# A change to a kernel

A Trainium2 kernel in Tile. Each change is traced through the code before it is run; then its result is given, and at the end why.

## The inputs

From the reference program:

~~~python
D_MODEL = 1024
BATCH = 1
SEQ = 256
DEPTH = 2
HEAD_DIM = 64
N_HEADS_A = 4
N_HEADS_B = 4
N_HEADS_C = 4
N_HEADS_D = 4
N_KV_D = 2
DIFF_DIM = HEAD_DIM // 2
IDX_HEADS = 8
IDX_DIM = 64
TOPK_MAX = 256
WINDOW = 128
BLOCK = 128
D_FF = 4 * D_MODEL
D_PLE = 256
ROPE_THETA = 10000.0
EPS = 1e-6
NEG_INF = -1e30
MIX_WIDTH = (N_HEADS_A + N_HEADS_B + N_HEADS_C + N_HEADS_D) * HEAD_DIM
SPLIT_WIDTHS = (
    N_HEADS_A * HEAD_DIM, N_HEADS_A * HEAD_DIM, N_HEADS_A * HEAD_DIM,
    IDX_HEADS * IDX_DIM, IDX_DIM, IDX_HEADS,
    N_HEADS_B * HEAD_DIM, N_HEADS_B * HEAD_DIM, N_HEADS_B * HEAD_DIM,
    N_HEADS_B,
    N_HEADS_C * HEAD_DIM, N_HEADS_C * HEAD_DIM, N_HEADS_C * HEAD_DIM,
    N_HEADS_D * HEAD_DIM, N_KV_D * HEAD_DIM, N_KV_D * HEAD_DIM,
)
D_IN = sum(SPLIT_WIDTHS)
ATTN_GROUPS = ((128, 1), (512, 4), (2048, 16))
N_GROUPS = len(ATTN_GROUPS)
HEADS_PER_GROUP = 6
N_ATTN_HEADS = N_GROUPS * HEADS_PER_GROUP
ATTN_WIDTH = N_ATTN_HEADS * HEAD_DIM
def setup_inputs(seed=0):
    out = dict(first_inputs(seed))
    for name, value in second_inputs(seed + 1).items():
        if name != "x":
            out[name + "_2"] = value
    return out
def setup_inputs(seed=0):
    import zlib
    import numpy as np
    out = dict(_drawn_inputs(seed))
    spreads = {}
    factors = {'lambda_q2': 5.467,
     'diff_subln': 2.851,
     'norm_pre_mlp': 2.765,
     'norm_post_mlp': 2.983,
     'rel_bias_2': 8.0,
     'b_in_2': 8.0,
     'sinks': 4.735}
    for name, (base, spread) in spreads.items():
        noise = np.random.default_rng([zlib.crc32(name.encode()), seed]).standard_normal(out[name].shape)
        drawn = base * np.exp(spread * noise) if base else spread * noise
        out[name] = __import__('jax').numpy.asarray(drawn.astype(out[name].dtype))
    for name, factor in factors.items():
        out[name] = (out[name] * factor).astype(out[name].dtype)
    return out
~~~

## The kernel

This version passes the check below. Parts that the changes do not touch are left out, as marked.

~~~python
import math
from contextlib import ExitStack, nullcontext
import numpy as np
import concourse.bass as bass
import concourse.tile as tile
from concourse import mybir
from concourse._compat import with_exitstack
F32 = mybir.dt.float32
F32R = mybir.dt.float32r
I32 = mybir.dt.int32
AF = mybir.ActivationFunctionType
ALU = mybir.AluOpType
AX = mybir.AxisListType
P = 128
D = 1024
S = 256
DEPTH = 2
NT = S // P
KT = D // P
# ... lines 20 to 108 left out
class Net:
    def __init__(self, ctx, tc, a, out):
# ... lines 111 to 114 left out
        self.keep = pool("keep", 1)
# ... lines 116 to 118 left out
        self.side = []
# ... lines 120 to 122 left out
        self.ident = self.keep.tile([P, P], F32, name="ident")
        self.mhalf = self.keep.tile([P, 4], F32, name="mhalf")
        self.nc.gpsimd.memset(self.mhalf, -0.5)
        self.band = {}
        for rows in (64, 32):
            m = self.band[rows] = self.keep.tile([P, P // rows], F32, name=f"band{rows}")
# ... lines 129 to 131 left out
        self.X = [self.keep.tile([P, D], F32, name=f"x{t}") for t in range(NT)]
    def push(self, gen):
        self.side.append(gen)
    def tick(self, n=1, active=2):
        for _ in range(n):
            for gen in self.side[:active]:
                if next(gen, self) is self:
                    self.side.remove(gen)
# ... lines 140 to 156 left out
    def until(self, *gens):
        while any(g in self.side for g in gens):
            self.tick()
    def drain(self):
        while self.side:
# ... lines 162 to 164 left out
    def load_const(self, key, queue=None):
        src = self.a[key]
        t = self.const.tile(list(src.shape), F32, name="c_" + key, tag="c_" + key)
# ... lines 168 to 190 left out
    def transpose_in(self, src, parts, t, n, k0=0):
        nc = self.nc
        ps = self.bank()
        for j in range(n):
            nc.tensor.transpose(ps[:, j * P:(j + 1) * P], src[:, j * P:(j + 1) * P], self.ident)
        hi, lo, _ = parts[k0 // 4]
        v = ps[:, :n * P].rearrange("p (k c) -> p k c", k=n)
        k0 %= 4
        self.split(v, hi[:, k0:k0 + n, t * P:(t + 1) * P], lo[:, k0:k0 + n, t * P:(t + 1) * P])
# ... lines 200 to 204 left out
    def mm_tok(self, ps, parts, t, kts, get, start=True, stop=True, kbase=0):
# ... lines 206 to 213 left out
    def mm_pair(self, pss, parts, t, kts, get, start=True, stop=True, kbase=0, apart=0):
        nc = self.nc
        sl = slice(t * P, (t + 1) * P)
        kts = list(kts)
        n0 = len(kts) - apart
        steps = [(*m, (0, 1)) for m in self.terms(kts[:n0], start)]
        steps += [(*m, (j,)) for j in range(2) for m in self.terms(kts[n0:], False)]
        end = [max(n for n, step in enumerate(steps) if j in step[3]) for j in range(2)]
        for n, (kt, x, w, js) in enumerate(steps):
            for j in js:
                ins = nc.tensor.matmul(pss[j], self.part(parts, kt)[x][:, sl], get(kt + kbase)[w][:, j * 512:(j + 1) * 512],
                                       start=start and n == 0, stop=stop and n == end[j])
                self.order(ins, n == j == 0)
            if n % 6 == 5:
                self.tick()
        return ins
    def mm_rows(self, pss, parts, get, nk=KT, start=True, first=None, left=3):
# ... lines 231 to 233 left out
        for j, (t, a, b) in enumerate(segs):
            if b > a:
                end = b == nk
                self.mm_pair(pss[t], parts, t, range(a, b), get, start and a == 0, end, apart=2 if end else 0)
# ... lines 238 to 240 left out
    def mm_dim(self, ps, parts, kts, get, c, start=True, stop=True, kbase=0, **kw):
# ... lines 242 to 263 left out
    def both(self, dst, ps, b=None):
# ... lines 265 to 282 left out
        ps = self.bank()
# ... lines 284 to 288 left out
        ps = self.bank()
# ... lines 290 to 320 left out
    def pv(self, t, pr, v, nh, done):
# ... lines 322 to 330 left out
        yield
# ... lines 332 to 405 left out
    def attend(self, t, qT, kT, v, vhead, add, dst, sink=None):
        sm = self.small.tile([P, 4], F32, name="sm", tag="sm")
        nm = self.small.tile([P, 4], F32, name="nm", tag="nm")
        pr = self.soft(t, lambda h: qT[t][:, h % 2, h // 2, :], lambda h: kT[:, h // 2, :(t + 1) * P], add, 0.125, 4,
                       sm, nm, sink)
        yield
        yield from self.pv(t, pr, lambda kb, h: v[kb][:, vhead(h) * 64:vhead(h) * 64 + 64], 4,
                           lambda po: self.finish(po, sm, dst))
    def index(self, t, iqT, ikT, iw, out):
# ... lines 415 to 419 left out
        for u in range(4):
# ... lines 421 to 432 left out
            yield
        mx = self.small.tile([P, 8], F32, name="top", tag="top")
        for r in range(TOPK // 8):
            nc.vector.max(mx, score[:, :nk])
            nc.vector.match_replace(score[:, :nk], mx, score[:, :nk], GONE)
            if r % 2 == 1:
                yield
# ... lines 440 to 442 left out
    def chain(self, *gens):
        for g in gens:
            yield from g
    def differ(self, i, t, qT, kT, v, mix):
# ... lines 447 to 450 left out
        yield
        df = wk.tile([P, 4, nk], F32, name="df", tag=f"df{t}")
        for u in range(2):
# ... lines 454 to 457 left out
            yield
# ... lines 459 to 466 left out
        yield
        def norm(po):
            o = wk.tile([P, 4, 64], F32, name="oc", tag="sc")
            sq = wk.tile([P, 4, 64], F32, name="ocs", tag="sc")
            p4 = po.rearrange("p (h e) -> p h e", h=4)
            nc.scalar.activation(o, p4, AF.Copy)
            nc.scalar.activation(sq, p4, AF.Square)
            v4 = self.small.tile([P, 4], F32, name="v4", tag="v4")
            nc.vector.tensor_reduce(v4, sq, axis=AX.X, op=ALU.add)
            r4 = self.rsqrt(v4, 1.0 / 64, EPS)
            nc.vector.tensor_tensor(o, o, r4[:, :, None].to_broadcast([P, 4, 64]), op=ALU.mult)
            nc.vector.tensor_tensor(mix[:, 512:768].rearrange("p (h e) -> p h e", h=4), o,
                                    self.subln[:, i, None, :].to_broadcast([P, 4, 64]), op=ALU.mult)
        yield from self.pv(t, df, lambda kb, h: v[kb][:, h * 64:h * 64 + 64], 4, norm)
    def layer1(self, i, xT):
        nc, a, wk, X = self.nc, self.a, self.wk, self.X
        w_in = a["w_in"][i]
        rstd = [None] * NT
        self.csr, self.snr = {64: [], 32: []}, {64: [], 32: []}
        def scale(t):
            rstd[t] = self.rsqrt(self.total(self.ssq[t]), 1.0 / D, EPS)
            for d in (64, 32):
                for src, dst in ((self.cs, self.csr), (self.sn, self.snr)):
                    m = wk.tile([P, d], F32, name=f"cr{d}", tag=f"cr{d}")
                    nc.vector.tensor_scalar(m, src[d][:, t, :], rstd[t], None, op0=ALU.mult)
                    dst[d].append(m)
        if i == 0:
            self.late += [lambda: scale(0), lambda: scale(1), self.constants]
        else:
            scale(0)
            self.late.append(lambda: scale(1))
        def proj(c0, n, get=None):
            get = get or self.w.cols(w_in, c0, n)
            res = []
            for t in range(NT):
                ps = self.bank(self.acc)[:, :n]
                n0 = 6 if self.early else KT
                self.mm_tok(ps, xT, t, range(n0), get, stop=n0 == KT)
                self.flush()
                if n0 < KT:
                    self.mm_tok(ps, xT, t, range(n0, KT), get, start=False)
                self.early = False
                res.append(ps)
            return res
        def keep(tag, ps, n, t):
            o = wk.tile([P, 256], F32, name=tag, tag=tag)[:, :n]
            nc.scalar.activation(o, ps, AF.Copy, scale=rstd[t])
            return o
        def roped(tag, pss, n, d):
            res = []
            for t in range(NT):
                o = wk.tile([P, 512 if n == 512 else 256], F32, name=tag, tag=tag)[:, :n]
                self.rope(o, pss[t], d, t)
                res.append(o)
            return res
        def q_alone(q, rows=64):
            qT = [wk.tile([P, 2, 2, P], F32, name="qT", tag="qT") for _ in range(64 // rows)]
            self.tr_alone(lambda r: qT[r // 2][:, r % 2], q, 2, rows)
            return qT
        def qT_kT(q, k):
            kT = wk.tile([P, 2, S], F32, name="kT", tag="kT")
            qT = []
            for t in range(NT):
                if q:
                    qT += q_alone(q[t])
                self.tr_heads(kT, k[t], t, 2)
            return qT, kT
        mix = [wk.tile([P, D], F32, name="mix", tag="mix") for _ in range(NT)]
        each = lambda f: [f(t) for t in range(NT)]
        ps = proj(768, 512, self.first if i == 0 else None)
        iq = roped("w2", ps, 512, 64)
        iqT = [wk.tile([P, 4, S], F32, name="iqT", tag="w4") for _ in range(2)]
        for t in range(NT):
            self.tr_alone(lambda r: iqT[r][:, :, t * P:(t + 1) * P], iq[t], 4)
        ps = proj(1280, 328, self.second if i == 0 else None)
        ik = roped("rq", [p[:, :64] for p in ps], 64, 64)
        ikT = wk.tile([P, 1, S], F32, name="ikT", tag="ikT")
        iw, bq = [], []
        for t in range(NT):
            ik2 = wk.tile([P, 2, 64], F32, name="ik2", tag="rq")
            nc.vector.tensor_copy(ik2, ik[t][:, None, :].to_broadcast([P, 2, 64]))
            self.tr_heads(ikT, ik2.rearrange("p a b -> p (a b)"), t, 1)
            o = self.small.tile([P, 8], F32, name="iw", tag="iw")
            nc.vector.tensor_scalar(o, ps[t][:, 64:72], rstd[t], 8 ** -0.5 * 64 ** -0.5, op0=ALU.mult, op1=ALU.mult)
            iw.append(o)
            bq.append(keep("bq", ps[t][:, 72:328], 256, t))
        sel = [None] * NT
        for t in range(NT):
            self.push(self.index(t, iqT, ikT, iw[t], sel))
# ... lines 556 to 571 stand in the diff
            z = self.small.tile([P, 4], F32, name="bz", tag="bz")
            e = self.small.tile([P, 4], F32, name="be", tag="be")
            o = self.small.tile([P, 4], F32, name="nlf", tag="nlf")
            nc.vector.scalar_tensor_tensor(z, ps[t][:, :4], rstd[t], self.bfor[:, i, :], op0=ALU.mult, op1=ALU.add)
            nc.vector.scalar_tensor_tensor(e, z, -1.0, z, op0=ALU.mult, op1=ALU.min)
            nc.scalar.activation(e, e, AF.Exp)
            nc.scalar.activation(e, e, AF.Ln, bias=1.0)
            nc.vector.tensor_scalar(z, z, 0.0, None, op0=ALU.min)
            nc.vector.tensor_tensor(o, e, z, op=ALU.subtract)
            nlf.append(o)
        cq = roped("rq", [p[:, 4:260] for p in ps], 256, 32)
        ps = proj(1608, 512)
        bk = each(lambda t: keep("bk", ps[t][:, :256], 256, t))
        vb = each(lambda t: keep("v", ps[t][:, 256:], 256, t))
        qTb, kTb = qT_kT(bq, bk)
        def att_b():
            pc = self.bank()
            nc.tensor.matmul(pc[:, 0:4], self.upper[:, :P], nlf[0], start=True, stop=True)
            nc.tensor.matmul(pc[:, 4:8], self.upper[:, P:], nlf[0], start=True, stop=False)
            nc.tensor.matmul(pc[:, 4:8], self.upper[:, :P], nlf[1], start=False, stop=True)
            ncum = self.small.tile([P, 2, 4], F32, name="ncum", tag="ncum")
            nc.vector.tensor_copy(ncum, pc[:, :8].rearrange("p (t h) -> p t h", t=2))
            dec = [wk.tile([P, 4, (t + 1) * P], F32, name="dec", tag=f"df{t}") for t in range(NT)]
            for h in range(4):
                if h % 2 == 0:
                    pr = self.bank()
                o = pr[:, (h % 2) * S:(h % 2 + 1) * S]
                nc.tensor.matmul(o, nlf[0][:, h:h + 1].to_broadcast([P, P]), self.upper, start=True, stop=False,
                                 skip_group_check=True)
                nc.tensor.matmul(o[:, P:], nlf[1][:, h:h + 1].to_broadcast([P, P]), self.upper[:, :P], start=False,
                                 stop=True, skip_group_check=True)
                for t in range(NT):
                    nk = (t + 1) * P
                    nc.vector.scalar_tensor_tensor(dec[t][:, h, :], o[:, :nk], ncum[:, t, h:h + 1],
                                                   self.causal[:, S - nk:], op0=ALU.subtract, op1=ALU.add)
                if h == 1:
                    yield
            yield
            for t in range(NT):
                yield from self.attend(t, qTb, kTb, vb, lambda h: h, lambda h: dec[t][:, h, :], mix[t][:, 256:512])
                yield
                if t == 0:
                    self.transpose_in(mix[t][:, :512], mT, t, 4)
# ... lines 615 to 620 stand in the diff
        _, kTc = qT_kT(None, ck)
        gen_c = [self.differ(i, t, lambda t: q_alone(cq[t], 32), kTc, vc, mix[t]) for t in range(NT)]
        for gen in gen_c:
            self.push(gen)
        ps = proj(2892, 512)
        dq = roped("rq", [p[:, :256] for p in ps], 256, 64)
        dk = roped("rk", [p[:, 256:384] for p in ps], 128, 64)
        vd = each(lambda t: keep("v", ps[t][:, 384:], 128, t))
        dk2 = []
        for t in range(NT):
            o = wk.tile([P, 2, 2, 64], F32, name="dk2", tag="rk")
            nc.vector.tensor_copy(o, dk[t].rearrange("p (g e) -> p g e", g=2)[:, :, None, :].to_broadcast([P, 2, 2, 64]))
            dk2.append(o.rearrange("p g a e -> p (g a e)"))
        self.until(gen_a, gen_b)
        get = self.w.rows(a["w_out"][i], 0, KT)
        pss = [[self.bank(self.acc) for _ in range(2)] for _ in range(NT)]
        m = self.mm_pair(pss[0], mT, 0, range(1), get, stop=False)
        with self.after([m]):
            qTd, kTd = qT_kT(dq, dk2)
        def att_d(t):
            yield from self.attend(t, qTd, kTd, vd, lambda h: h // 2, lambda h: self.window[:, S - (t + 1) * P:],
                                   mix[t][:, 768:1024], self.sink[:, i, :])
        gen_d = [att_d(t) for t in range(NT)]
        for gen in gen_d:
            self.push(gen)
        gmlp = self.row(a["norm_pre_mlp"][i])
# ... lines 647 to 658 stand in the diff
            o = wk.tile([P, D], F32, name="xg", tag="mix")
            nc.vector.tensor_tensor(o, X[t], gmlp, op=ALU.mult)
            xg.append(o)
        gain(0)
        hT = self.new_parts(KT)
        def norm(t):
            ss = self.square_sum(pss[t])
            u = wk.tile([P, D], F32, name="u", tag="w4")
            for j in range(2):
                sl = slice(j * 512, (j + 1) * 512)
                nc.vector.tensor_tensor(u[:, sl], pss[t][j], gboth[:, sl], op=ALU.mult)
            r = self.rsqrt(self.total(ss), 1.0 / D, EPS)
            for j in range(2):
                sl = slice(j * 512, (j + 1) * 512)
                nc.vector.scalar_tensor_tensor(xg[t][:, sl], u[:, sl], r, xg[t][:, sl], op0=ALU.mult, op1=ALU.add)
                self.transpose_in(xg[t][:, sl], hT, t, 4, 4 * j)
            us[t], rs[t] = u, r
        def update(t):
            u = us[t]
            for j in range(2):
                sl = slice(j * 512, (j + 1) * 512)
                self.pin(nc.vector.scalar_tensor_tensor(u[:, sl], pss[t][j], rs[t], gpost[:, sl], op0=ALU.mult,
# ... lines 681 to 691 stand in the diff
        self.late += [lambda: norm(1), lambda: ahead()]
        NG = D_FF // 512
        first = []
        def ahead():
            self.w.pinned = True
            first.append(self.w.load(a["w_mlp_up"][i], 0, 4, 512, 512))
            self.w.pinned = False
        def up(f):
            if f == 1:
                rest = self.w.load(a["w_mlp_up"][i], 4, 4, 512, 512)
                get = lambda kt: (rest if kt >= 4 else first[0])(kt)
            else:
                get = self.w.cols(a["w_mlp_up"][i], f * 512, 512)
            rT = self.new_parts(4)
            if f == 0:
                ps = [self.bank() for _ in range(NT)]
                def relu2(t):
                    r = wk.tile([P, 512], F32, name="rlu", tag="w2")
                    nc.scalar.activation(r, ps[t], AF.Relu)
                    self.pin(nc.vector.tensor_tensor(r, ps[t], r, op=ALU.mult))
                    self.transpose_in(r, rT, t, 4)
                for t in range(NT):
                    self.mm_tok(ps[t], hT, t, range(KT), get)
                    self.flush()
                relu2(0)
                self.late += [lambda: relu2(1), lambda: update(0), lambda: update(1)]
                return rT
            hi, lo, _ = rT[0]
            for c in (0, 2):
                r = wk.tile([P, 2, S], F32, name="rlu", tag="w2")
                for e in range(2):
                    ps = self.wide()
                    self.mm_wide(ps, hT, range(KT), get, (c + e) * P)
                    self.flush()
                    self.both(r[:, e], ps)
                rf = r.rearrange("p e c -> p (e c)")
                nc.vector.scalar_tensor_tensor(rf, rf, 0.0, rf, op0=ALU.max, op1=ALU.mult)
                self.split(r, hi[:, c:c + 2, :], lo[:, c:c + 2, :])
            return rT
        pin = wk.tile([P, NT, D_PLE], F32, name="pin", tag="w2")
        self.pin(nc.gpsimd.dma_start(pin, a["p"][i, 0].rearrange("(t p) d -> p t d", p=P)))
        prev = up(0)
        gpost_mlp = self.row(a["norm_post_mlp"][i])
        accs = [[self.bank(self.acc) for _ in range(2)] for _ in range(NT)]
        for f in range(NG - 2):
            cur = up(f + 1)
            get = self.w.rows(a["w_mlp_down"][i], f * 4, 4)
            for t in range(NT):
                self.mm_pair(accs[t], prev, t, range(4), get, start=f == 0, stop=False, kbase=f * 4)
            prev = cur
            self.strict = True
            if f == 0:
                pT = self.new_parts(2)
                for t in range(NT):
                    self.transpose_in(pin[:, t, :], pT, t, 2)
            if f == 1 and i == 0:
                self.push(self.setup2())
            if f == 2:
                ssq = [self.square_sum([X[t][:, :512], X[t][:, 512:]], True) for t in range(NT)]
        cur = up(NG - 1)
        get = self.w.rows(a["w_mlp_down"][i], 4 * NG - 8, 8)
        xT = self.new_parts(KT)
        def norm_mlp(t):
            rr = self.small.tile([P, 2], F32, name="rr", tag="rr")
            nc.vector.tensor_scalar(rr[:, 0:1], self.total(ssq[t]), 1.0 / D, EPS, op0=ALU.mult, op1=ALU.add)
            nc.vector.reciprocal(rr[:, 0:1], rr[:, 0:1])
            nc.vector.scalar_tensor_tensor(rr[:, 1:2], rr[:, 0:1], 1.0 / D, rr[:, 0:1], op0=ALU.mult, op1=ALU.mult)
            ss = self.square_sum(accs[t])
            u = wk.tile([P, D], F32, name="u", tag="w4")
            for j in range(2):
                sl = slice(j * 512, (j + 1) * 512)
                nc.vector.scalar_tensor_tensor(u[:, sl], accs[t][j], rr[:, 0:1], gpost_mlp[:, sl], op0=ALU.mult,
                                               op1=ALU.mult)
            r = self.rsqrt(self.total(ss), rr[:, 1:2], EPS)
            for j in range(2):
                sl = slice(j * 512, (j + 1) * 512)
                z = nc.vector.scalar_tensor_tensor(X[t][:, sl], u[:, sl], r, X[t][:, sl], op0=ALU.mult, op1=ALU.add)
                self.transpose_in(X[t][:, sl], xT, t, 4, 4 * j)
            return z
        z0 = []
# ... lines 772 to 776 left out
        pp = [wk.tile([P, D], F32, name="pp", tag="mix") for _ in range(NT)]
        for t in range(NT):
            ps = [self.bank() for _ in range(2)]
            self.mm_pair(ps, pT, t, range(2), gp)
            for j in range(2):
                nc.scalar.activation(pp[t][:, j * 512:(j + 1) * 512], ps[j], AF.Copy)
        get = self.w.rows(a["w_ple_gate"][i], 0, KT)
# ... lines 784 to 787 left out
        pss = [[self.bank(self.acc) for _ in range(2)] for _ in range(NT)]
# ... lines 789 to 796 left out
        def gated(t):
            for j in range(2):
                sl = slice(j * 512, (j + 1) * 512)
                s = wk.tile([P, 512], F32, name="sg", tag="w2")
                nc.scalar.activation(s, pss[t][j], AF.Sigmoid)
# ... lines 802 to 810 left out
        self.mm_rows(pss, xT, get, first=lambda: gated(0), left=2)
        self.late.append(lambda: gated(1))
        return nT
    def begin(self):
# ... lines 815 to 819 left out
        pos_i = self.wk.tile([NT, P], I32, name="pos_i", tag="rq")
# ... lines 821 to 843 left out
        pos_f = self.wk.tile([NT, P], F32, name="pos_f", tag="rk")
        nc.vector.tensor_copy(pos_f, pos_i)
        ps = self.bank()
# ... lines 847 to 883 left out
    def block1(self, depth=DEPTH):
        b = dict(w2=5, w4=3, sc=4, rq=4, rk=4, bq=2, bk=2, v=5, cr64=4, cr32=4, qT=5, kT=2, mix=2, ikT=1, pt=2,
# ... lines 886 to 892 left out
    def setup2(self):
# ... lines 894 to 904 left out
        yield
        for g in range(N_GROUPS):
            yield
# ... lines 908 to 911 left out
        yield
# ... lines 913 to 918 left out
        for j, ps in enumerate(halves):
# ... lines 920 to 933 left out
    def window_heads(self, g, t, h0, nh, qT, kT, v, tab, og, sm, nm):
# ... lines 935 to 938 left out
        yield
        yield from self.pv(t, pr, lambda kb, h: v[kb][:, (h0 + h) * 64:(h0 + h + 1) * 64], nh,
                           lambda po: self.nc.vector.tensor_copy(og[:, hs, :], po.rearrange("p (h e) -> p h e", h=nh)))
    def mix_groups(self, t, og, sm, nm, yT):
# ... lines 943 to 962 left out
        yield
        self.transpose_in(og[0].rearrange("p h e -> p (h e)"), yT, t, 3)
    def layer2(self, l, xT):
# ... lines 966 to 971 left out
        ps = self.bank()
# ... lines 973 to 992 left out
        for g in range(N_GROUPS):
# ... lines 994 to 1003 left out
            for t in range(NT):
# ... lines 1005 to 1007 left out
                o = wk.tile([P, 512], F32, name="va", tag="v")[:, :384]
# ... lines 1009 to 1014 left out
            for t in range(NT):
                og[g][t] = wk.tile([P, 6, 64], F32, name="og", tag="og")
                for h0, nh in ((0, 4), (4, 2)):
                    self.push(self.window_heads(g, t, h0, nh, qT, kT, v, tab, og[g][t], sms[t], nms[t]))
        yT = self.new_parts(3)
        for t in range(NT):
            self.push(self.mix_groups(t, [og[g][t] for g in range(N_GROUPS)], sms[t], nms[t], yT))
        R = [dict() for _ in range(RET_HEADS)]
        cs, sn = self.retcs[:, 0, :], self.retcs[:, 1, :]
        def ret_qk(h):
# ... lines 1025 to 1029 left out
            for key, c0 in (("q", QR), ("k", KR)):
# ... lines 1031 to 1044 left out
                r[key] = o
# ... lines 1046 to 1131 left out
        mT = self.new_parts(KT)
        wap = a["w_attn_proj_2"][l]
        for c2 in range(4):
# ... lines 1135 to 1148 left out
            hi, lo, _ = mT[c2 // 2]
# ... lines 1150 to 1156 left out
        get = self.w.rows(a["w_out_2"][l], 0, KT)
        pss = [[self.bank(self.acc) for _ in range(2)] for _ in range(NT)]
        hT = self.new_parts(KT)
        z = []
        def ln1(t):
            with self.after(z):
                z.append(self.layer_norm(t, pss[t], g1, b1, lambda j: self.transpose_in(
                    X[t][:, j * 512:(j + 1) * 512], hT, t, 4, 4 * j)))
        self.mm_rows(pss, mT, get, first=lambda: ln1(0))
        self.late.append(lambda: ln1(1))
        starts = list(range(0, D_FF_2, 512))
        def ff(f0):
# ... lines 1169 to 1172 left out
            if f0 == 0:
                gets = load(0, n)
                self.behind(z[0], *self.made(6))
                pss = [[self.bank() for _ in range(2)] for _ in range(NT)]
                for t, j, k0, k1 in ((0, 0, 0, 8), (0, 1, 0, 4), (1, 0, 0, 8), (0, 1, 4, 8), (1, 1, 0, 8)):
                    self.mm_tok(pss[t][j], hT, t, range(k0, k1), gets[j], k0 == 0, k1 == 8)
                    if j == 1:
                        self.flush()
                def silu(t):
                    s = wk.tile([P, 512], F32, name="fs", tag="yr")
                    nc.scalar.activation(s, pss[t][0], AF.Silu)
                    nc.vector.tensor_tensor(s, s, pss[t][1], op=ALU.mult)
# ... lines 1185 to 1206 left out
        for n, f0 in enumerate(starts[:-2]):
            cur = ff(starts[n + 1])
            get = self.w.rows(wd, 4 * n, 4)
            for t in range(NT):
                self.mm_pair(accs[t], prev, t, range(4), get, start=n == 0, stop=False, kbase=4 * n)
# ... lines 1212 to 1215 left out
        get = self.w.rows(wd, k0, nk)
# ... lines 1217 to 1265 left out
def kernel(**inputs):
# ... lines 1267 to 1269 left out
    from concourse import mybir as _mybir
    from concourse.bass_utils import run_bass_kernel_spmd as _run
# ... lines 1272 to 1287 left out
~~~

## The check

Each version is built for the chip and then run in the instruction-level simulator with its race detector on. The run must end, and the outputs must be finite and agree with the reference within bounds. A version can fail by a data race, a semaphore race, a deadlock, NaN or inf, wrong values, a read of memory that it has not written, or a refusal by the build. The simulator fills memory that was never written with NaN and refuses most reads of bytes that still belong to an earlier tile. Tile gives a tile its slot at its first write; tiles of one tag take their slots in the order in which the code first writes them, while other ready work may be reordered; a deadlock over slots is found when the kernel is built.

## Change 1, to the kernel above

~~~diff
--- before.py
+++ after.py
@@ -556,16 +556,6 @@
         if i == 0:
             self.setup1b()
         self.pin(nc.scalar.preload_act_table_set("natural_log_exp_and_others"))
-        ps = proj(0, 512)
-        q = roped("rq", [p[:, :256] for p in ps], 256, 64)
-        k = roped("rk", [p[:, 256:] for p in ps], 256, 64)
-        qTa, kTa = qT_kT(q, k)
-        ps = proj(512, 256)
-        va = each(lambda t: keep("v", ps[t], 256, t))
-        def att_a(t):
-            yield from self.attend(t, qTa, kTa, va, lambda h: h, lambda h: sel[t][:, :(t + 1) * P], mix[t][:, 0:256])
-        gen_a = self.chain(*each(att_a))
-        self.push(gen_a)
         ps = proj(2120, 260)
         nlf = []
         for t in range(NT):
@@ -615,6 +605,16 @@
         mT = self.new_parts(KT)
         gen_b = att_b()
         self.push(gen_b)
+        ps = proj(0, 512)
+        q = roped("rq", [p[:, :256] for p in ps], 256, 64)
+        k = roped("rk", [p[:, 256:] for p in ps], 256, 64)
+        qTa, kTa = qT_kT(q, k)
+        ps = proj(512, 256)
+        va = each(lambda t: keep("v", ps[t], 256, t))
+        def att_a(t):
+            yield from self.attend(t, qTa, kTa, va, lambda h: h, lambda h: sel[t][:, :(t + 1) * P], mix[t][:, 0:256])
+        gen_a = self.chain(*each(att_a))
+        self.push(gen_a)
         ps = proj(2380, 512)
         ck = roped("rk", [p[:, :256] for p in ps], 256, 32)
         vc = each(lambda t: keep("v", ps[t][:, 256:], 256, t))
@@ -647,12 +647,15 @@
         gboth = self.row(a["norm_post_mix"][i])
         self.pin(nc.vector.tensor_tensor(gboth, gboth, gmlp, op=ALU.mult))
         self.transpose_in(mix[1][:, :512], mT, 1, 4)
-        self.side.sort(key=lambda gen: gen in (gen_c[1], gen_d[1]))
         self.mm_pair(pss[0], mT, 0, range(1, 4), get, start=False, stop=False)
-        self.until(gen_c[0], gen_d[0])
-        self.transpose_in(mix[0][:, 512:], mT, 0, 4, 4)
+        self.mm_pair(pss[1], mT, 1, range(2), get, stop=False)
+        self.until(*gen_c)
+        for t in range(NT):
+            self.transpose_in(mix[t][:, 512:768], mT, t, 2, 4)
         self.mm_pair(pss[0], mT, 0, range(4, 6), get, start=False, stop=False)
-        self.mm_pair(pss[1], mT, 1, range(2), get, stop=False)
+        self.mm_pair(pss[1], mT, 1, range(2, 4), get, start=False, stop=False)
+        self.until(gen_d[0])
+        self.transpose_in(mix[0][:, 768:], mT, 0, 2, 6)
         self.mm_pair(pss[0], mT, 0, range(6, 8), get, start=False, apart=2)
         xg = []
         def gain(t):
@@ -681,11 +684,10 @@
                                                         op1=ALU.mult))
             self.pin(nc.vector.tensor_tensor(X[t], X[t], u, op=ALU.add))
         us, rs = [None] * NT, [None] * NT
-        self.mm_pair(pss[1], mT, 1, range(2, 4), get, start=False, stop=False)
+        norm(0)
+        self.mm_pair(pss[1], mT, 1, range(4, 6), get, start=False, stop=False)
         self.drain()
-        self.transpose_in(mix[1][:, 512:], mT, 1, 4, 4)
-        self.mm_pair(pss[1], mT, 1, range(4, 6), get, start=False, stop=False)
-        norm(0)
+        self.transpose_in(mix[1][:, 768:], mT, 1, 2, 6)
         self.mm_pair(pss[1], mT, 1, range(6, 8), get, start=False, apart=2)
         gain(1)
         gpost = self.row(a["norm_post_mix"][i])
~~~

### Trace

1. Hunks in order.
- Hunk 1 removes the group A block (`proj(0, 512)`, `qTa`, `kTa`, `va`, `gen_a`) from before `proj(2120, 260)`. Tags rq, rk, qT, kT, v.
- Hunk 2 puts that block after `self.push(gen_b)`. The order in `self.side` becomes B before A.
- Hunk 3 drops the sort, waits on both `gen_c`, and splits the transposes into 512:768 (n=2, k0=4) and 768: (n=2, k0=6). It also moves the `pss[1]` matmuls.
- Hunk 4 moves `norm(0)` earlier, runs `pss[1]` range(4, 6) before `drain`, and transposes `mix[1][:, 768:]`.

2. Who writes `mix[0][:, 0:256]`, and who reads it first? The writer is `att_a(0)`, through `self.finish(po, sm, dst)` with dst `mix[t][:, 0:256]`. The reader is in `att_b`: `if t == 0: self.transpose_in(mix[t][:, :512], mT, t, 4)`. It covers columns 0:256 of A as well as 256:512 of B. Tile draws its dependencies from the order in which instructions are traced, so a read traced before the write gets no edge from that write.

3. Order before the change. `side` = [index0, index1, gen_a, gen_b], and `tick` advances `self.side[:active]` with `active=2`. `gen_a` takes an active place first, and its A(0) needs only the yield in `attend` plus those of `pv`. That puts A(0)'s finish ahead of B's transpose.

4. Order after the change. `side` = [index0, index1, gen_b, gen_a]. Let y be the number of yields in `pv`. Line 331 shows one; the rest of `pv` is left out.
- `gen_b`: next 1 ends at `if h == 1: yield`, next 2 at the bare `yield`, next 3 at the yield in `attend`. Nexts 4 to 3+y end in `pv`, next 4+y runs finish and the `yield` after `attend`, and next 5+y runs the transpose.
- `gen_a`: next 1 ends in `attend` after `soft`, nexts 2 to 1+y end in `pv`, and next 2+y at the latest runs finish for t=0.
- B runs first within a tick. A(0) is therefore written in time only if B's head start is at most 2 ticks: with lead L, A's finish falls at B's next L+2+y, which must be no later than 4+y.

5. How large is the lead? Each index generator has 4 yields in `for u in range(4)` plus TOPK/16 in the top-k loop. TOPK is left out; at 64 that makes 8 yields and 9 nexts.
- `mm_pair` ticks at `n % 6 == 5`. With hi/lo terms, about 3 steps per kt over 8 kt give 24 steps, or 4 ticks. The body of `mm_tok` is left out, so whether it ticks the same way is not printed.
- If it does, each `proj` gives about 8 ticks over two token tiles. `proj(2120, 260)` and `proj(1608, 512)` give about 16 before `gen_b` is pushed, which finishes the index generators.
- `gen_b` is then alone in `side` during `proj(0, 512)` and `proj(512, 256)`, about 16 more ticks, against 5+y needed. The transpose is traced before `att_a` is even pushed.
- If TOPK is larger, the index generators still end somewhere within those 32 ticks unless they need more than about 30 nexts, and B still leads by more than 2.
- If `mm_tok` did not tick, both index generators would end together in `until`, B and A would start level, and the order would hold. The moved block was placed between projections so that side work overlaps them, which points to ticking, but that line is unseen.

6. What the early read meets. `mix[0]` got its slot at B(0)'s finish, which wrote 256:512 only. `nc.tensor.transpose(..., src[:, 0:128], ...)` for j=0 and j=1 reads columns 0:256, which this tile has not yet written. In layer 0 those bytes are unwritten or belong to an earlier tile. Tile orders A's later write after the read, so this is not a race. It is a read of bytes `mix[0]` does not own.

7. Slot counts in layer 0, from the printed `b`.
- v=5: vb 2, va 2, vc 2, vd 2. This is the same total as before, and vb's readers are now traced earlier, so they free first.
- kT=2: kTb, kTa, then kTc takes kTb's slot. B's readers depend on nothing from C.
- qT=5: qTb 2 and qTa 2, then C's tiles reuse B's slots.
- rq=4: ik 2, ik2 2, cq 2, q 2, dq 2. cq is read by `q_alone(cq[t], 32)` in `differ`. q takes two slots beside cq, and dq reuses q's once `qT_kT` has read them. No cycle forms.

8. Does `att_a` find `sel[t]`? It is filled by `index`, which precedes `gen_a` in `side` and started far earlier, so it is set.

9. The new transposes.
- k0=4, n=2: `parts[1]`, `hi[:, 0:2]`. k0=6: `parts[1]`, `hi[:, 2:4]`. Together they cover the old four chunks.
- `until(*gen_c)` precedes the 512:768 reads, `until(gen_d[0])` precedes `mix[0][:, 768:]`, and `drain` precedes `mix[1][:, 768:]`.
- `mix[1][:, :512]` follows `until(gen_a, gen_b)`, which covers both writers.

10. Accumulation groups. `pss[1]` runs range(2) with start, then 2-4, 4-6 and 6-8 with stop, each kt once and after its transpose. `pss[0]` runs 0, 1-4, 4-6, 6-8. `norm(0)` follows the last `pss[0]` matmul and `gain(0)`, whose `xg` slot reuses `mix[0]` after its last read.

11. Weighing. Hunks 3 and 4 close on their `until` and `drain` lines, and no slot deadlock appears. The open fault is step 6, fixed in trace order and so present on every schedule, provided the projections tick. It is met in layer 0 at B's transpose of `mix[0][:, :512]`. The forecast is a refused read of unwritten or stale memory. NaN is the runner-up if the bytes are fresh and merely filled.

Verdict before the run: it reads memory that it has not written, or goes out of bounds (chance of passing: 12 in 100).

### Result

The version produced NaN or inf.

~~~text
NonfiniteError: bank_991 has 32768 nan elements, 50%
~~~

## Trying a fix

Step 6 found this fault. The 32768 nan elements are 128 partitions by 256 columns, 50% of one 128 by 512 bank: the j=0 and j=1 transposes of `mix[0][:, 0:256]`. The repair must trace the read after both writers; `until(gen_a, gen_b)` guarantees that.

~~~diff
--- before.py
+++ after.py
@@ -601,6 +601,4 @@
                 yield from self.attend(t, qTb, kTb, vb, lambda h: h, lambda h: dec[t][:, h, :], mix[t][:, 256:512])
                 yield
-                if t == 0:
-                    self.transpose_in(mix[t][:, :512], mT, t, 4)
         mT = self.new_parts(KT)
         gen_b = att_b()
@@ -633,4 +631,5 @@
             dk2.append(o.rearrange("p g a e -> p (g a e)"))
         self.until(gen_a, gen_b)
+        self.transpose_in(mix[0][:, :512], mT, 0, 4)
         get = self.w.rows(a["w_out"][i], 0, KT)
         pss = [[self.bank(self.acc) for _ in range(2)] for _ in range(NT)]
~~~

Both groups have written `mix[0][:, :512]` when `until(gen_a, gen_b)` returns, and the first reader of `mT` for t=0 is the `mm_pair` below, so the read is complete whatever the tick counts. No tile is added and the bank is freed after its split. The remaining risk is a fault in hunks 3 and 4 that the NaN hid, such as a slot wait around the earlier `norm(0)`, or a value bound; neither shows in the printed lines. Chance of passing: 85 in 100.

The patched version passed the check.

The run confirms that tracing the read after both writers cures the fault; the patched version was not run on a chip. It keeps every line of the change. It gives up the transpose of `mix[0][:, :512]` as side work, which now stands between `until` and the first `w_out` matmul. Splitting it by columns, each half traced after its own writer's finish, would keep it as side work. No hunk was tested alone.

## Why change 1 failed

Tile builds dependencies from access history in trace order, so a read traced before the write does not wait for it. In the passing kernel `gen_a` was pushed ahead of `gen_b`, and its finish for tile 0 was traced before the transpose in `att_b`. Nothing but that order protected the read.

A chip would be harmed too (not run): by the code, chunks 0 and 1 of `mT` for tile 0 would hold stale SBUF bytes instead of group A's output, and feed the `w_out` matmuls.

The trace in hindsight. The trace reached the right cause but expected a refused read; the check reported NaN. Step 11, "a refused read of unwritten or stale memory", is false: the read ran and carried the NaN fill, the case ranked second. The last sentence of step 6, "a read of bytes `mix[0]` does not own", is false for the same reason: the bytes lay in the slot that `mix[0]` already held, and the NaN fill shows that no earlier tile had written them. Step 7, "rq=4: ik 2, ik2 2, cq 2, q 2, dq 2", omits `pos_i` in `begin`, also tagged rq: 11 tiles in the printed lines, not 10. Its kT and qT counts also leave out `kTd` and `qTd`, and with qT=5 one slot is still free after qTb and qTa. Step 5 rested on the left-out `mm_tok`, `pv` and a guessed TOPK; the result settles that B's transpose was traced before A's finish. The patched version moves only that transpose and passes, which supports the conclusion of step 7, that no cycle forms, and steps 8 to 10.

To carry over. When a change reorders generators pushed onto an interleaving queue, check every read inside one generator that spans columns written by another, and confirm that the writer is still traced first. A PE transpose's read of unwritten columns in a tile that already holds its slot can surface as NaN rather than as a refused read when no earlier tile has written those bytes.
